# A change to a kernel

A Trainium2 kernel in raw Bass for eight cores. Each change is traced through the code before it is run; then its result is given, and at the end why.

## The inputs

From the reference program:

~~~python
D_MODEL = 1024
BATCH = 4
SEQ = 4096
DEPTH = 1
GRID_W = 64
HEAD_DIM = 64
N_NA_HEADS = D_MODEL // 128
NA_WIDTH = N_NA_HEADS * HEAD_DIM
WIN_H = 8
WIN_W = 16
N_FOURIER_GROUPS = 4
FOURIER_WIDTH = D_MODEL // 2
FOURIER_GROUP_DIM = FOURIER_WIDTH // N_FOURIER_GROUPS
IN_WIDTH = 3 * NA_WIDTH + FOURIER_WIDTH + 2 * D_MODEL
D_FF = 4 * D_MODEL
N_MOD = 6
EPS = 1e-6
def setup_inputs(seed: int = 0) -> dict:
    key = jax.random.key(seed)
    ks = jax.random.split(key, 18)
    f32 = jnp.float32
    def nrm(k, shape, fan_in):
        return jax.random.normal(k, shape, f32) * (fan_in ** -0.5)
    L = DEPTH
    return {
        "x": jax.random.normal(ks[0], (BATCH, SEQ, D_MODEL), f32),
        "c": jax.random.normal(ks[1], (BATCH, D_MODEL), f32),
        "norm1_w": 1.0 + 0.05 * jax.random.normal(ks[2], (L, D_MODEL), f32),
        "norm2_w": 1.0 + 0.05 * jax.random.normal(ks[3], (L, D_MODEL), f32),
        "w_ada": nrm(ks[4], (L, D_MODEL, N_MOD * D_MODEL), D_MODEL) * 0.5,
        "b_ada": 0.02 * jax.random.normal(ks[5], (L, N_MOD * D_MODEL), f32),
        "w_in": nrm(ks[6], (L, D_MODEL, IN_WIDTH), D_MODEL),
        "b_in": 0.02 * jax.random.normal(ks[7], (L, IN_WIDTH), f32),
        "q_norm_w": 1.0 + 0.05 * jax.random.normal(ks[8], (L, HEAD_DIM), f32),
        "k_norm_w": 1.0 + 0.05 * jax.random.normal(ks[9], (L, HEAD_DIM), f32),
        "rpb": 0.1 * jax.random.normal(ks[10], (L, N_NA_HEADS, 2 * WIN_H - 1, 2 * WIN_W - 1), f32),
        "w_na_out": nrm(ks[11], (L, NA_WIDTH, D_MODEL), NA_WIDTH),
        "w_fn_out": nrm(ks[12], (L, FOURIER_WIDTH, D_MODEL), FOURIER_WIDTH),
        "b_fn_out": 0.02 * jax.random.normal(ks[13], (L, D_MODEL), f32),
        "w_o": nrm(ks[14], (L, D_MODEL, D_MODEL), D_MODEL),
        "w_mlp_in": nrm(ks[15], (L, D_MODEL, D_FF), D_MODEL),
        "w_mlp_out": nrm(ks[16], (L, D_FF, D_MODEL), D_FF),
    }
~~~

## The kernel

This version passes the check below. Parts that the changes do not touch are left out, as marked.

~~~python
import contextlib
import numpy as np
import ml_dtypes
import concourse.bass as bass
import concourse.mybir as mybir
from concourse.bass_utils import run_bass_kernel_spmd
F32 = mybir.dt.float32
BF16 = mybir.dt.bfloat16
AF = mybir.ActivationFunctionType
ALU = mybir.AluOpType
AX = mybir.AxisListType
EPS = 1e-6
KB = 1024
ARENA_BYTES = 206 * KB
NEG = -30000.0
LAG = 2
BT_PARTS = (((0, 1280, 256, 256), (256, 128, 256, 512)), ((0, 1408, 128, 256), (128, 128, 384, 512)))
BT_HEAD = 896
ZORD = [0, 32] + list(range(1, 32))
def phase_a_steps():
    qkv = [(kind, idx) for idx in range(4) for kind in "qkv"]
    fold = [x for i in range(8) for x in (qkv[i], ("w", i))] + [("b", 0)] + qkv[8:]
    last = ["q0", "k0", "v0", "q1", "k1", "v1", "q2", "k2", "m0", "q3", "k3", "v2", "K0", "K1", "V0", "K2", "K3", "m1",
            "V1", "v3"]
    groups = [["q0", "q1", "q2", "k0", "q3", "k1", "v0", "k2", "v1", "k3", "v2", "v3"],
              [kind + str(idx) for kind, idx in fold], [kind + str(idx) for kind, idx in qkv], last]
    order = [(g, name) for g, names in enumerate(groups) for name in names]
    base = [[g for g, _ in order].index(i) for i in range(4)]
    inject = {}
    def put(i, *what):
        inject.setdefault(i, []).append(what)
    cost = {"w": 0.2, "b": 0.2, "K": 0.5, "V": 0.5}
    at = [0]
    for _, name in order:
        at.append(at[-1] + cost.get(name[0], 1))
    def ahead(t):
        return max(1, next(i for i, u in enumerate(at) if u >= min(t, at[-1])))
    halo = next(i for i, (_, name) in enumerate(order) if name == "K0")
    due = [(q, at[base[q // 2]] - 2 - 5 * (1 - q % 2)) for q in range(2, 8)] + [(8, at[halo] - 2), (9, at[-1] - 4.5), (10, at[-1])]
    for q, t in due:
        put(ahead(t - 7.5), "S", 2 * q)
        put(ahead(t - 6.5), "S", 2 * q + 1)
        put(ahead(t - 5), "L", q)
        put(ahead(t - 4.2), "D", q)
        if q <= 8:
            put(ahead(t - 1.5), "B", q, 0)
            put(ahead(t), "B", q, 1)
    for h in range(8):
        put(base[2] - 3 + 3 * h, "E", h)
    steps = [("B", 0, 0), ("B", 0, 1), ("B", 1, 0), ("B", 1, 1)]
    pend, seen, j = {}, set(), 0
    for p in range(len(order) + LAG):
        steps += inject.get(p, [])
        if p < len(order):
            g, name = order[p]
# ... lines 56 to 76 left out
        for t, h, at in ((0, 0, 1), (0, 1, 3), (1, 0, 7), (1, 1, 9)):
            fill[b + at].append(("V", M, t, h, 0))
            fill[b + at + 1].append(("V", M, t, h, 1))
        for t, e, at in ((0, 0, 6), (0, 1, 7), (1, 0, 11), (1, 1, 12)):
# ... lines 81 to 91 left out
def build_program():
    nc = bass.Bass("TRN2", target_bir_lowering=False)
    def din(name, shape, dt=F32):
        return nc.dram_tensor(name, list(shape), dt, kind="ExternalInput").ap()
# ... lines 96 to 111 left out
    out_d = nc.dram_tensor("out", [2048, 1024], F32, kind="ExternalOutput").ap()
    S_d = nc.dram_tensor("scr_rows", [64, 64, 512], BF16, kind="Internal").ap()
    S_v = S_d.rearrange("(k h) n c -> k (h n) c", h=2)
    win_v = win_d.rearrange("(kc p) n -> p kc n", p=128)
    wuT_v = wuT_d.rearrange("(g p) n -> p g n", p=128)
    wada_v = wada_d.rearrange("(kc p) n -> p kc n", p=128)
    wna_v = wna_d.rearrange("(a p) n -> p a n", p=128)
# ... lines 119 to 124 left out
    STEPS = phase_a_steps()
    PROJ = [s for s in STEPS if s[0] == "P"]
    NP = len(PROJ)
    QK = [s for s in PROJ if s[5] >= 0]
    NQ = len(QK)
    KJ = [s[5] for s in QK if s[2] == "k"]
    NK = len(KJ)
    EVP = {s[1]: n + 1 for n, s in enumerate(s for s in PROJ if s[5] < 0)}
    FIRST = {kind: min(s[1] for s in PROJ if s[2] == kind) for kind in "qkvwbm"}
    PM = [s[1] for s in PROJ if s[2] == "m"]
    PWB = max(s[1] for s in PROJ if s[2] in "wb")
    ITEMS = [(lp, h) for lp in range(16) for h in range(8)]
    FILL = filler()
    STEPS16 = [(qt, tb) for qt in range(4) for tb in range(4)]
    BEG, END, EVA, EVD = {}, {}, {}, {}
    def use_ends(key, by_act):
        END[key] = len(END) + 1
        if by_act:
            EVA[key] = len(EVA) + 1
        else:
            EVD[key] = len(EVD) + 1
    for it in range(129):
# ... lines 147 to 158 left out
    AT = {n: key for key, n in BEG.items()}
    es = contextlib.ExitStack()
    with es:
        arena = es.enter_context(nc.sbuf_tensor("arena", [128, ARENA_BYTES // 2], BF16))
        PS_all = es.enter_context(nc.psum_tensor("ps_all", [128, 4096], F32))
        def sem(name):
            return es.enter_context(nc.semaphore(name))
        def V(off, shape, dt):
            n = int(np.prod(shape[1:]))
            esz = 2 if dt == BF16 else 4
            off = int(off)
            assert off % 4 == 0 and off + n * esz <= ARENA_BYTES, (off, shape)
            v = arena[0:shape[0], off // 2:(off + n * esz) // 2]
            if dt == F32:
                v = v.bitcast(F32)
            if len(shape) == 3:
                v = v.rearrange("p (a b) -> p a b", a=shape[1])
            elif len(shape) == 4:
                v = v.rearrange("p (a b c) -> p a b c", a=shape[1], b=shape[2])
            return v
        def bank(k):
            return PS_all[:, k * 512:(k + 1) * 512]
        def pair(k):
            return PS_all[:, k * 1024:(k + 1) * 1024]
        def bank_bf(k):
            return bank(k).bitcast(BF16)
        def bc(ap, shape):
            return ap.to_broadcast(list(shape))
# ... lines 187 to 202 left out
        stat = V(2688, [128, 64], F32)
# ... lines 204 to 208 left out
        wada_buf = [V((14 + i * 8) * KB, [128, 8, 512], BF16) for i in range(4)]
        hT_own = V(14 * KB, [128, 8, 2048], BF16)
        qT = V(46 * KB, [128, 4, 2048], BF16)
        kT = V(62 * KB, [128, 4, 2304], BF16)
        hTh = V(80 * KB, [128, 8, 256], BF16)
        Vaug = V(86 * KB, [128, 18, 8, 65], BF16)
        btab = V(105 * KB, [128, 4, 2 * BT_HEAD], BF16)
        btab_h = V(105 * KB, [128, 8, BT_HEAD], BF16)
        Wqkv = [V((131 + i * 8) * KB, [128, 8, 512], BF16) for i in range(3)]
        xs = [V((155 + i * 2) * KB, [128, 1024], BF16) for i in range(4)]
        Wup = V(163 * KB, [128, 8, 512], BF16)
        wuT = V(171 * KB, [128, 4, 1024], BF16)
        wada2 = V(171 * KB, [128, 8, 512], BF16)
        xin = [V((179 + i * 4) * KB, [128, 1024], F32) for i in range(3)]
        junk = V(191 * KB, [128, 1024], BF16)
        kf = [V(o * KB, [128, 512], F32) for o in (193, 195)]
        rstd = [V((199 + i * 2) * KB, [128, 512], F32) for i in range(2)]
        sq = [V((203 + i) * KB, [128, 512], BF16) for i in range(3)]
        attT = V(46 * KB, [128, 4, 2048], BF16)
        tmpS = [V(119 * KB + i * 2560, [128, 1280], BF16) for i in range(2)]
        Pb = [V(193 * KB + i * 2560, [128, 1280], BF16) for i in range(3)]
        att = [V(202 * KB + i * KB, [128, 8, 64], BF16) for i in range(2)]
        rec = [V(204 * KB + i * 32, [128, 8], F32) for i in range(2)]
        Ops = [bank(b)[:, 0:260].rearrange("p (a b) -> p a b", a=4) for b in (3, 4)]
        hTs = [V((131 + i * 4) * KB, [128, 8, 256], BF16) for i in range(2)]
        Vb = [V((80 + i) * KB, [128, 512], BF16) for i in range(4)]
        X1b = [V((139 + i * 2) * KB, [128, 2, 512], BF16) for i in range(2)]
        XC_OFF = [155 * KB, 155 * KB + 2560, 155 * KB + 5120, 187 * KB, 187 * KB + 2560]
# ... lines 237 to 239 left out
        YT = V(80 * KB, [128, 4, 2048], BF16)
        Zv = YT.rearrange("p g (b c l) -> p c (g b) l", b=4, c=64)
        WgA = [V(o * KB, [128, 8, 256], BF16) for o in (171, 175, 163, 167)]
        WgB = [V(o * KB, [128, 8, 256], BF16) for o in (143, 139, 131, 135)]
        Wna = V(147 * KB, [128, 4, 1024], BF16)
# ... lines 245 to 260 left out
        xs2 = [V(o * KB, [128, 1024], BF16) for o in (128, 78, 203, 6)]
        junk2 = V(4 * KB, [128, 1024], BF16)
        aTq = [V((187 + i * 8) * KB, [128, 8, 512], BF16) for i in range(2)]
        sqf = [V(o * KB, [128, 512], F32) for o in (128, 78)]
        s_cst, s_sm, s_gbc = sem("cst_in"), sem("smalls_in"), sem("gbc_in")
        s_wa, s_sc, s_rep = [sem(f"wada_in{i}") for i in range(4)], sem("silu"), sem("silu_rep")
        s_mod, s_m1, s_vk, s_ak = sem("mod1_mm"), sem("mod1_ready"), sem("dve_own"), sem("act_own")
        s_win = {k: sem(f"w{k}_in") for k in "qrkvw"}
        s_ss, s_lnx = sem("x_ss"), sem("x_ln")
        s_x, s_rst, s_xs = [sem(f"x_in{i}") for i in range(3)], sem("x_rstd"), sem("xs_ready")
        s_tp, s_tpe, s_tpa = sem("tp_done"), sem("hT_ready"), sem("hT_ready_act")
        s_pj, s_pe_ev = sem("proj_done"), sem("proj_out")
        s_sq, s_bn, s_ln, s_rs, s_qk, s_kw = sem("qk_sq"), sem("qk_sum"), sem("qk_ln"), sem("qk_rstd"), sem("qk_normed"), sem("k_weighted")
        s_twb, s_bt, s_bte, s_wa2, s_m2 = sem("twb_in"), [sem(f"btab_in{i}") for i in range(8)], sem("btab_exp"), sem("wada2_in"), sem("mod2_ready")
        s_S, s_S5, s_ex, s_P, s_PV = sem("scores"), sem("scores_fifth"), sem("exp"), sem("probs"), sem("pv")
        s_rec, s_fin = sem("att_rec"), sem("att_norm")
        s_mu, s_mA, s_mD = sem("spare_mm"), sem("spare_act"), sem("spare_dve")
        s_x1w, s_xc, s_zB = [sem("x1_out0"), sem("x1_out1")], [sem(f"xc_in{i}") for i in range(5)], sem("z_lower")
        s_wna, s_wg, s_wf, s_wfn = sem("wna_in"), [sem(f"wg_in{i}") for i in range(4)], [sem("wf_in0"), sem("wf_in1")], sem("wfn_ready")
        s_mg, s_sa, s_sb, s_t1, s_t2, s_m = sem("mg_mm"), sem("sig_a"), sem("sig_b"), sem("mg_t1"), sem("mg_t2"), sem("mT_ready")
        s_so, s_wo = [sem("wo_in0"), sem("wo_in1")], sem("wo_ready")
        s_xr, s_C, s_acc = [sem(f"xr_in{i}") for i in range(4)], sem("wo_mm"), sem("acc_x1")
        s_xs2, s_tp2, s_h2 = sem("xs2_ready"), sem("tp2_done"), sem("h2T_ready")
        s_w1 = [sem("w1_in0"), sem("w1_in1")]
        s_st2, s_w2 = [sem("w2_in0"), sem("w2_in1")], sem("w2_ready")
        s_u, s_sqf, s_a, s_d, s_ac2, s_out = sem("up_mm"), sem("up_sq"), sem("up_act"), sem("down_mm"), sem("acc_add"), sem("out_done")
        def spare_free(e, key):
            n = BEG[key]
            if n >= 3:
                old = AT[n - 3]
                if old in EVA:
                    e.wait_ge(s_mA, EVA[old])
                else:
                    e.wait_ge(s_mD, EVD[old])
        def spare(key):
            return bank(5 + BEG[key] % 3)
        def pos(t, jj):
            return 512 * t + 128 * jj if jj < 4 else 1024 + 128 * t
        def zcols(k1):
            return Zv[:, k1:k1 + 1] if k1 in (0, 32) else Zv[:, k1:65 - k1:64 - 2 * k1]
        def pe_program(e):
            def mod2(out, i):
                if i in (0, 1, 6, 7):
                    for kc in range(8):
                        ins = e.matmul(out, lhsT=screp[:, kc, :], rhs=wada2[:, kc, :], start=(kc == 0), stop=(kc == 7))
                else:
                    for cb in range(4):
                        for kc in range(8):
                            ins = e.matmul(out[:, cb:cb + 1], lhsT=wada2[:, kc, cb * 128:(cb + 1) * 128],
                                           rhs=scb[:, kc:kc + 1], start=(kc == 0), stop=(kc == 7))
                return ins
            def transposes(q, half):
                b = 2 * q + half
                tp = bank_bf(b if b < 4 else 0)
                e.wait_ge(s_xs, 2 * q + 2)
                if b >= 4:
                    e.wait_ge(s_tpe, b - 2)
                for k in range(4):
                    for t in range(2):
                        kc = 4 * half + k
                        ins = e.transpose(out=tp[:, k * 256 + t * 128:k * 256 + (t + 1) * 128],
                                          in_=xs[(2 * q + t) % 4][:, kc * 128:(kc + 1) * 128], identity=ident)
                ins.then_inc(s_tp)
# ... lines 324 to 387 left out
            def scores(i):
                lp, h = ITEMS[2 * i]
                c1, hp, nt = max(lp + 2, 3), h // 2, 4 if lp < 2 else 5
                if i >= 1:
                    e.wait_ge(s_ex, i)
                for u in range(nt):
                    for t in range(2):
                        jj = u if t == 1 or nt == 4 else (u - 1) % 5
                        pr = slice(64 * t, 64 * t + 64)
                        if t == 1 and jj == 4:
                            e.wait_ge(s_S5, i - 7)
                        ins = e.matmul(PS_all[:, pos(t, jj):pos(t, jj) + 128],
                                       lhsT=kT[pr, hp, (c1 - jj) * 128:(c1 - jj + 1) * 128],
                                       rhs=qT[pr, hp, lp * 128:(lp + 1) * 128], start=True, stop=True)
                        if t == 0 and jj == 4:
                            ins.then_inc(s_S5)
                ins.then_inc(s_S)
            def att_tp(lp):
                key = ("att", lp)
                e.wait_ge(s_fin, 2 * lp + 2)
                spare_free(e, key)
                tpa = spare(key).bitcast(BF16)
                attf = att[lp % 2].rearrange("p a b -> p (a b)")
                for hp in range(4):
                    ins = e.transpose(out=tpa[:, hp * 128:(hp + 1) * 128], in_=attf[:, hp * 128:(hp + 1) * 128],
                                      identity=ident)
                ins.then_inc(s_mu)
            def fill(f):
                if f[0] == "T":
                    _, M, half = f
                    e.wait_ge(s_xs, 2 * (9 + M) + 2)
                    spare_free(e, f)
                    tp = spare(f).bitcast(BF16)
                    for k in range(4):
                        for t in range(2):
                            kc = 4 * half + k
                            ins = e.transpose(out=tp[:, k * 256 + t * 128:k * 256 + (t + 1) * 128],
                                              in_=xs[(18 + 2 * M + t) % 4][:, kc * 128:(kc + 1) * 128], identity=ident)
                    ins.then_inc(s_mu)
                elif f[0] == "V":
                    _, M, t, h, part = f
                    key = f[:4]
                    if part == 0:
                        if h == 1 and t == 0:
                            e.wait_ge(s_mD, EVD[("T", M, 1)])
                        spare_free(e, key)
                    for kc in range(4 * part, 4 * part + 4):
                        lhsT = hTs[M % 2][:, kc, t * 128:(t + 1) * 128] if h == 1 else hT_own[:, kc, 2 * M + t::16]
                        ins = e.matmul(spare(key), lhsT=lhsT, rhs=Wup[:, kc, :], start=(kc == 0), stop=(kc == 7))
                    if part == 1:
                        ins.then_inc(s_mu)
                elif f[0] == "X":
                    _, M, t, x = f
                    e.wait_ge(s_mA, EVA[("V", M, t, 1)])
                    spare_free(e, f)
                    e.matmul(spare(f), lhsT=frow[0][x], rhs=Vb[2 * t], start=True, stop=False)
                    e.matmul(spare(f), lhsT=frow[1][x], rhs=Vb[2 * t + 1], start=False, stop=True).then_inc(s_mu)
                elif f[0] == "m":
                    e.wait_ge(s_wa2, 16 * (f[1] + 1))
                    spare_free(e, f)
                    mod2(spare(f), f[1]).then_inc(s_mu)
                elif f[0] == "Z":
                    k1 = f[1]
                    c, sl = k1 % 32 // 2, k1 % 2
                    rows = slice(64 if k1 == 32 else 0, 64 if k1 == 0 else 128)
                    if k1 == 0:
                        e.wait_ge(s_twb, 16)
                    if k1 % 2 == 0:
                        e.wait_ge(s_xc[c % 5], 32 * (c // 5 + 1))
                    spare_free(e, f)
                    for g in range(4):
                        gs = slice(g * 128, (g + 1) * 128)
                        zo = spare(f).rearrange("p (t g l) -> p g t l", t=4, g=4)[:, g]
                        ins = e.matmul(zo, lhsT=Xc[c % 5][rows, sl, gs], rhs=Tc[c % 5][rows, sl, :],
                                       start=True, stop=(k1 != 0))
                        if k1 == 0:
                            ins = e.matmul(zo, lhsT=brow[64:65, gs], rhs=twb[64:65, :], start=False, stop=True)
                    ins.then_inc(s_mu)
            e.wait_ge(s_qk, NQ)
            e.wait_ge(s_kw, NK)
            e.wait_ge(s_pe_ev, len(EVP))
            scores(0)
            for it, (lp, h) in enumerate(ITEMS):
                if it % 2 == 0 and it + 2 < 128:
                    scores(it // 2 + 1)
                for f in FILL[it]:
                    fill(f)
                e.wait_ge(s_P, it // 2 + 1)
                if h % 4 == 0 and lp >= 1:
                    e.wait_ge(s_fin, 2 * (lp - 1) + h // 4 + 1)
                c1, nt = max(lp + 2, 3), 4 if lp < 2 else 5
                for jj in range(nt):
                    ins = e.matmul(Ops[h // 4][:, h % 4, :], lhsT=Pb[it // 2 % 3][:, pos(it % 2, jj):pos(it % 2, jj) + 128],
                                   rhs=Vaug[:, c1 - jj, h, :], start=(jj == 0), stop=(jj == nt - 1))
                ins.then_inc(s_PV)
                if h == 3 and lp > 0:
                    att_tp(lp - 1)
            att_tp(15)
            for f in FILL[128]:
                fill(f)
            e.wait_ge(s_ex, 64)
            e.wait_ge(s_wna, 16)
            e.wait_ge(s_wfn, 8)
            e.wait_ge(s_mD, len(EVD))
            for it in range(32):
                oc, tb = it // 4, it % 4
                kb = 4 * (it % 2)
                cols = slice(tb * 512, (tb + 1) * 512)
                oA = slice(oc * 128, (oc + 1) * 128)
                oG = slice((oc % 2) * 128, (oc % 2 + 1) * 128)
                if it % 8 == 0:
                    e.wait_ge(s_wg[it // 8], 32)
                if it >= 2:
                    e.wait_ge(s_t2, it - 1)
                for kc in range(8):
                    e.matmul(bank(kb), lhsT=WgA[oc // 2][:, kc, oG], rhs=hT_own[:, kc, cols], start=(kc == 0), stop=(kc == 7))
                for kc in range(8):
                    e.matmul(bank(kb + 1), lhsT=WgB[oc // 2][:, kc, oG], rhs=hT_own[:, kc, cols], start=(kc == 0),
                             stop=(kc == 7))
                for hp in range(4):
                    e.matmul(bank(kb + 2), lhsT=Wna[:, hp, oA], rhs=attT[:, hp, cols], start=(hp == 0),
                             stop=(hp == 3))
                for gq in range(4):
                    ins = e.matmul(bank(kb + 3), lhsT=Wfn[:, gq, oA], rhs=YT[:, gq, cols], start=(gq == 0),
                                   stop=(gq == 3))
                ins.then_inc(s_mg)
            def tp2(q):
                e.wait_ge(s_xs2, 2 * q + 2)
                for half in range(2):
                    b = 2 * q + half
                    if b >= 2:
                        e.wait_ge(s_h2, b - 1)
                    for k in range(4):
                        for t in range(2):
                            kc = 4 * half + k
                            ins = e.transpose(out=bank_bf(4 + half)[:, k * 256 + t * 128:k * 256 + (t + 1) * 128],
                                              in_=xs2[(2 * q + t) % 4][:, kc * 128:(kc + 1) * 128], identity=ident)
                    ins.then_inc(s_tp2)
            e.wait_ge(s_t2, 31)
            e.wait_ge(s_wo, 8)
            for g in range(16):
# ... lines 529 to 538 left out
                if g == 3:
                    e.wait_ge(s_t2, 32)
                if g >= 3 and g % 2 == 1:
                    tp2((g - 3) // 2)
            def up(i):
# ... lines 544 to 546 left out
                if qt == 0:
                    e.wait_ge(s_h2, 4 * tb + 4)
                for fc in range(8):
                    n = 8 * i + fc
# ... lines 551 to 575 left out
            for i in range(16):
                if i + 1 < 16:
                    up(i + 1)
                if i == 0:
                    e.wait_ge(s_h2, 16)
                down(i)
        def act_program(e):
            own = 0
            def square(n):
                e.wait_ge(s_x[n % 3], 16 * (n // 3 + 1))
                e.activation(out=junk, in_=xin[n % 3], func=AF.Square, accum_out=stat[:, n:n + 1]).then_inc(s_ss)
            def rnorm(q):
                st = stat[:, 2 * q:2 * q + 2]
                e.wait_ge(s_ss, 2 * q + 2)
                e.activation(out=st, in_=st, func=AF.Ln, scale=1.0, bias=eps1k).then_inc(s_lnx)
                e.wait_ge(s_lnx, q + 1)
                e.activation(out=st, in_=st, func=AF.Exp, scale=-0.5).then_inc(s_rst)
            e.wait_ge(s_sm, 16)
            e.activation(out=sc_sb, in_=c_sb, func=AF.Silu).then_inc(s_sc)
            e.wait_ge(s_vk, 1)
            for q in range(2):
                for n in (2 * q, 2 * q + 1):
                    if n >= 1:
                        e.wait_ge(s_ss, n)
                    square(n)
                rnorm(q)
# ... lines 602 to 608 left out
            for s in STEPS:
                if s[0] == "S":
                    e.wait_ge(s_ss, s[1])
                    square(s[1])
                elif s[0] == "L":
# ... lines 614 to 623 left out
                elif s[0] == "Q":
# ... lines 625 to 628 left out
                    if j >= 2:
                        e.wait_ge(s_qk, j - 1)
                    e.activation(out=rs, in_=bank(7)[:, 0:n], func=AF.Ln, scale=1.0, bias=eps64).then_inc(s_ln)
                    e.wait_ge(s_ln, j + 1)
                    e.activation(out=rs, in_=rs, func=AF.Exp, scale=-0.5).then_inc(s_rs)
                elif s[0] == "E":
                    h = s[1]
                    e.wait_ge(s_bt[h], 16)
                    e.activation(out=btab_h[:, h, :], in_=btab_h[:, h, :], func=AF.Exp).then_inc(s_bte)
            def exp(i):
                nk = 1024 if i < 8 else 1280
                e.wait_ge(s_S, i + 1)
                if i >= 2:
                    e.wait_ge(s_P, i - 1)
                e.activation(out=tmpS[i % 2][:, 0:nk], in_=PS_all[:, 0:nk], func=AF.Exp).then_inc(s_ex)
            def fill(f):
                if f[0] == "S":
                    e.wait_ge(s_ss, f[1])
                    square(f[1])
                elif f[0] == "L":
                    rnorm(f[1])
                elif f[0] == "V" and f[4] == 1:
                    _, M, t, h, _ = f
                    e.wait_ge(s_mu, END[f[:4]])
                    if M >= 1:
                        e.wait_ge(s_mu, END[("X", M - 1, t, 1)])
                    e.activation(out=Vb[2 * t + h], in_=spare(f[:4]), func=AF.Copy).then_inc(s_mA)
                elif f[0] == "X" and f[3] == 1:
                    _, M, t, _ = f
                    e.wait_ge(s_mu, END[f])
                    if M >= 1:
                        e.wait_ge(s_x1w[t], 32 * M)
                    e.activation(out=X1b[t][:, 1, :], in_=spare(f), func=AF.Copy).then_inc(s_mA)
                elif f[0] == "Z":
                    k1 = f[1]
                    w = 1 if k1 in (0, 32) else 2
                    zin = spare(f).rearrange("p (b s g l) -> p b s g l", b=2, s=2, l=8)
                    e.wait_ge(s_mu, END[f])
                    if k1 == 0:
                        e.wait_ge(s_PV, 96)
                    e.activation(out=zcols(k1)[64:128], in_=zin[64:128, 1, 0:w], func=AF.Copy).then_inc(s_zB)
            e.wait_ge(s_qk, NQ)
            exp(0)
# ... lines 672 to 678 left out
            for it in range(32):
                oc, kb, st = it // 4, 4 * (it % 2), it % 2
                e.wait_ge(s_mg, it + 1)
                if it >= 2:
                    e.wait_ge(s_t2, it - 1)
                e.activation(out=sa[st], in_=bank(kb), func=AF.Sigmoid, bias=bin_pp[:, 16 + oc:17 + oc],
                             scale=1.0).then_inc(s_sa)
# ... lines 686 to 688 left out
            for g in range(16):
                st = stat[:, 40 + g:41 + g]
                e.wait_ge(s_acc, g + 1)
                e.activation(out=junk2, in_=acc[g], func=AF.Square, accum_out=st).then_inc(s_ak)
                own += 1
                e.wait_ge(s_ak, own)
                e.activation(out=st, in_=st, func=AF.Ln, scale=1.0, bias=eps1k).then_inc(s_ak)
                own += 1
                e.wait_ge(s_ak, own)
                e.activation(out=st, in_=st, func=AF.Exp, scale=-0.5).then_inc(s_ak)
                own += 1
                e.wait_ge(s_ak, own)
                if g >= 4:
                    e.wait_ge(s_tp2, 2 * ((g - 4) // 2) + 2)
                e.activation(out=xs2[g % 4], in_=acc[g], func=AF.Copy, scale=st).then_inc(s_xs2)
            for n in range(128):
                e.wait_ge(s_u, n + 1)
                if n >= 2:
                    e.wait_ge(s_a, n - 1)
                e.activation(out=sqf[n % 2], in_=bank(n % 4), func=AF.Square).then_inc(s_sqf)
        def dve_program(e):
            own = 0
# ... lines 711 to 715 left out
            e.tensor_scalar(out=n1w32, in0=n1w, scalar1=32.0, scalar2=None, op0=ALU.mult)
            e.tensor_scalar(out=n2w32, in0=n2w, scalar1=32.0, scalar2=None, op0=ALU.mult)
            e.tensor_copy(out=bu_bf, in_=bin_pp[:, 12:16]).then_inc(s_vk)
            own += 1
            e.wait_ge(s_sc, 1)
            e.tensor_copy(out=scb, in_=sc_sb)
            e.tensor_copy(out=screp, in_=bc(sc_sb.unsqueeze(2), [128, 8, 128])).then_inc(s_rep)
            def scale_x(q):
                e.wait_ge(s_rst, q + 1)
                if q >= 11:
                    e.wait_ge(s_mu, END[("T", q - 11, 1)])
                elif q >= 2:
                    e.wait_ge(s_tp, 2 * (q - 2) + 2)
                for n in (2 * q, 2 * q + 1):
                    e.tensor_scalar(out=xs[n % 4], in0=xin[n % 3], scalar1=stat[:, n:n + 1], scalar2=None,
                                    op0=ALU.mult).then_inc(s_xs)
            scale_x(0)
            scale_x(1)
            e.wait_ge(s_mod, 1)
            e.tensor_tensor(out=ppx[:, 0:16], in0=bank(7)[:, 0:16], in1=bada_pp[:, 0:16], op=ALU.add).then_inc(s_vk)
            own += 1
            e.wait_ge(s_vk, own)
            e.scalar_tensor_tensor(out=gs1, in0=ppx[:, 8:16], scalar=1.0, in1=n1w32, op0=ALU.add,
                                   op1=ALU.mult).then_inc(s_m1)
            e.wait_ge(s_m1, 1)
            def mod2(out, i, signal):
                sec, half = (4 + i) // 2, (4 + i) % 2
                if sec in (2, 5):
                    dst = (gate1_bc if sec == 2 else gate2_bc)[:, half * 512:(half + 1) * 512]
                    if i == 0:
                        e.wait_ge(s_gbc, 32)
                    e.tensor_tensor(out=dst, in0=out, in1=dst, op=ALU.add).then_inc(signal)
                else:
                    c0 = (sec - 1) * 8 + half * 4
                    e.tensor_tensor(out=ppx[:, c0:c0 + 4], in0=out[:, 0:4],
                                    in1=bada_pp[:, sec * 8 + half * 4:sec * 8 + half * 4 + 4], op=ALU.add).then_inc(signal)
            for s in STEPS:
# ... lines 753 to 768 left out
                elif s[0] == "P":
# ... lines 770 to 774 left out
                    if kind == "v":
                        e.tensor_copy(out=Vaug[:, 4 * o + idx, :, 0:64],
                                      in_=bank(k).rearrange("p (a b) -> p a b", a=8)).then_inc(s_pe_ev)
                    elif kind == "w":
                        e.tensor_copy(out=Wup[:, idx, :], in_=bank(k)).then_inc(s_pe_ev)
                    elif kind == "b":
                        e.tensor_copy(out=brow[64:65, :], in_=bank(k)[64:65, :]).then_inc(s_pe_ev)
                    else:
                        mod2(bank(k), idx, s_pe_ev)
# ... lines 784 to 798 left out
            def probs(i):
                lp, h = ITEMS[2 * i]
                S, P, tab = tmpS[i % 2], Pb[i % 3], btab[:, h // 2]
                e.wait_ge(s_ex, i + 1)
                if i < 4:
                    e.wait_ge(s_bte, h + 2)
# ... lines 805 to 815 left out
            def att_rec(lp, half):
                hs = slice(half * 4, half * 4 + 4)
                e.wait_ge(s_PV, 8 * lp + 4 * half + 4)
                if lp >= 2:
                    e.wait_ge(s_fin, 2 * lp - 2)
                e.reciprocal(out=rec[lp % 2][:, hs], in_=Ops[half][:, :, 64]).then_inc(s_rec)
            def att_norm(lp, half):
                hs = slice(half * 4, half * 4 + 4)
                e.wait_ge(s_rec, 2 * lp + half + 1)
                if lp >= 2 and half == 0:
                    e.wait_ge(s_mu, END[("att", lp - 2)])
                e.tensor_tensor(out=att[lp % 2][:, hs, :], in0=Ops[half][:, :, 0:64],
                                in1=bc(rec[lp % 2][:, hs].unsqueeze(2), [128, 4, 64]), op=ALU.mult).then_inc(s_fin)
            def att_out(lp):
                key = ("att", lp)
                e.wait_ge(s_mu, END[key])
                e.tensor_tensor(out=attT[:, :, lp * 128:(lp + 1) * 128],
                                in0=spare(key).bitcast(BF16)[:, 0:512].rearrange("p (a b) -> p a b", a=4),
                                in1=bc(bin_pp[:, 8:12].unsqueeze(2), [128, 4, 128]), op=ALU.add).then_inc(s_mD)
            def fill(f):
                if f[0] == "T":
                    _, M, half = f
                    tp = spare(f).bitcast(BF16)
                    e.wait_ge(s_mu, END[f])
                    if half == 0:
                        if M >= 2:
                            e.wait_ge(s_mu, END[("V", M - 2, 1, 1)])
                        else:
                            e.wait_ge(s_pj, NP)
                    for k in range(4):
                        kc = 4 * half + k
                        ins = e.tensor_scalar(out=hTs[M % 2][:, kc, :], in0=tp[:, k * 256:(k + 1) * 256],
                                              scalar1=gs1[:, kc:kc + 1], scalar2=sh1[:, kc:kc + 1], op0=ALU.mult,
                                              op1=ALU.add)
                    ins.then_inc(s_mD)
                elif f[0] == "D":
                    scale_x(f[1])
                elif f[0] == "X" and f[3] == 0:
                    _, M, t, _ = f
                    e.wait_ge(s_mu, END[f])
                    if M >= 1:
                        e.wait_ge(s_x1w[t], 32 * M)
                    e.tensor_copy(out=X1b[t][:, 0, :], in_=spare(f)).then_inc(s_mD)
                elif f[0] == "m":
                    e.wait_ge(s_mu, END[f])
                    mod2(spare(f), f[1], s_mD)
                elif f[0] == "Z":
                    k1 = f[1]
                    w = 1 if k1 in (0, 32) else 2
                    zin = spare(f).rearrange("p (b s g l) -> p b s g l", b=2, s=2, l=8)
                    e.wait_ge(s_zB, ZORD.index(k1) + 1)
                    e.tensor_copy(out=zcols(k1)[0:65], in_=zin[0:65, 0, 0:w]).then_inc(s_mD)
                elif f[0] == "F":
                    r = f[1]
                    e.wait_ge(s_wf[r % 2], 32 * (r // 2 + 1))
                    e.scalar_tensor_tensor(out=Wfn[:, r // 2, (r % 2) * 512:(r % 2 + 1) * 512], in0=stgb[r % 2], scalar=svec,
                                           in1=stga[r % 2], op0=ALU.mult, op1=ALU.add).then_inc(s_wfn)
# ... lines 873 to 897 left out
            for it in range(32):
                oc, kb, st = it // 4, 4 * (it % 2), it % 2
                e.wait_ge(s_sa, it + 1)
                if it >= 2:
                    e.wait_ge(s_m, it - 1)
                e.tensor_tensor(out=t1[st], in0=bank(kb + 2), in1=sa[st], op=ALU.mult).then_inc(s_t1)
                e.wait_ge(s_sb, it + 1)
                e.scalar_tensor_tensor(out=t2[st].rearrange("p (l c) -> p l c", l=8),
                                       in0=bank(kb + 3).rearrange("p (c l) -> p l c", l=8),
                                       scalar=bfn_pp[:, oc:oc + 1], in1=sbg[st].rearrange("p (l c) -> p l c", l=8),
                                       op0=ALU.add, op1=ALU.mult).then_inc(s_t2)
            e.wait_ge(s_m2, 1)
            def h2(q):
                for half in range(2):
                    b = 2 * q + half
                    e.wait_ge(s_tp2, b + 1)
                    for k in range(4):
                        kc = 4 * half + k
                        ins = e.tensor_scalar(out=h2T[:, kc, q * 256:(q + 1) * 256],
                                              in0=bank_bf(4 + half)[:, k * 256:(k + 1) * 256],
                                              scalar1=gs2[:, kc:kc + 1], scalar2=sh2[:, kc:kc + 1], op0=ALU.mult,
                                              op1=ALU.add)
                    ins.then_inc(s_h2)
# ... lines 921 to 926 left out
            def relu2(i):
                if i >= 2:
                    e.wait_ge(s_d, 8 * (i - 1))
                for fc in range(8):
                    n = 8 * i + fc
                    e.wait_ge(s_sqf, n + 1)
                    e.scalar_tensor_tensor(out=aTq[i % 2][:, fc, :], in0=bank(n % 4), scalar=0.0, in1=sqf[n % 2],
                                           op0=ALU.is_gt, op1=ALU.mult).then_inc(s_a)
            relu2(0)
            h2(7)
            for i in range(16):
# ... lines 938 to 940 left out
                for tl in range(4):
                    for half in range(2):
# ... lines 943 to 945 left out
                        if qt >= 1 and tl == 0 and half == 0:
                            e.wait_ge(s_ac2, 8 * (i - 4) + 8)
                        e.tensor_tensor(out=acc[g][:, hc], in0=bank(4 + n % 4), in1=acc[g][:, hc], op=ALU.add).then_inc(s_ac2)
        def pool_program(e):
            for nb in range(4):
                e.dma_start(out=wada_buf[nb], in_=wada_v[:, :, nb * 512:(nb + 1) * 512]).then_inc(s_wa[nb], 16)
            for i in range(2):
                e.dma_start(out=Wqkv[0][:, :, 256 * i:256 * i + 256],
                            in_=win_v[:, :, 256 * i:256 * i + 256]).then_inc(s_win["qr"[i]], 16)
            for i, kind in ((1, "k"), (2, "v")):
                for hf in range(2):
                    ks = slice(4 * hf, 4 * hf + 4)
                    e.dma_start(out=Wqkv[i][:, ks, :], in_=win_v[:, ks, i * 512:(i + 1) * 512]).then_inc(s_win[kind], 16)
            def wada2_in(i):
                e.dma_start(out=wada2, in_=wada_v[:, :, (4 + i) * 512:(5 + i) * 512]).then_inc(s_wa2, 16)
            for s in STEPS:
# ... lines 962 to 977 left out
                        wada2_in(1 + PM.index(p - 1))
                elif s[0] == "Q" and s[1] in KJ:
                    j = s[1]
                    i, (_, p, _, idx, o, _, _) = KJ.index(j), QK[j]
                    n = 512 if o < 4 else 256
                    e.wait_ge(s_qk, j + 1)
                    e.tensor_scalar(out=kT[:, idx, o * 512:o * 512 + n], in0=kf[i % 2][:, 0:n], scalar1=kw8, scalar2=None,
                                    op0=ALU.mult).then_inc(s_kw)
            e.wait_ge(s_pj, NP)
            e.dma_start(out=Wna, in_=wna_v).then_inc(s_wna, 16)
            e.dma_start(out=WgB[0], in_=win_v[:, :, 3072:3328]).then_inc(s_wg[0], 16)
            e.wait_ge(s_qk, NQ)
            e.dma_start(out=twb[64:65, :], in_=twb_d).then_inc(s_twb, 16)
            for i in range(3, 8):
                e.wait_ge(s_mu, END[("m", i - 1)])
                wada2_in(i)
            e.wait_ge(s_mu, END[("m", 7)])
            for i in range(2):
                e.dma_start(out=WgA[i], in_=win_v[:, :, 2048 + 256 * i:2304 + 256 * i]).then_inc(s_wg[i], 16)
            e.wait_ge(s_mu, END[("V", 7, 1, 1)])
            e.wait_ge(s_x1w[0], 32 * 8)
            e.wait_ge(s_x1w[1], 32 * 8)
            e.wait_ge(s_xc[15 % 5], 32 * (15 // 5 + 1))
            for i in range(1, 4):
                if i >= 2:
                    e.dma_start(out=WgA[i], in_=win_v[:, :, 2048 + 256 * i:2304 + 256 * i]).then_inc(s_wg[i], 16)
                e.dma_start(out=WgB[i], in_=win_v[:, :, 3072 + 256 * i:3328 + 256 * i]).then_inc(s_wg[i], 16)
            e.wait_ge(s_PV, 128)
            e.wait_ge(s_mD, len(EVD))
            nwo = 0
            for it in range(32):
                e.wait_ge(s_t1, it + 1)
                e.wait_ge(s_t2, it + 1)
                e.tensor_tensor(out=mT[:, it // 4, (it % 4) * 512:(it % 4 + 1) * 512], in0=t1[it % 2], in1=t2[it % 2],
                                op=ALU.add).then_inc(s_m)
# ... lines 1013 to 1016 left out
            def w1(qt):
                for kc in range(8):
                    e.dma_start(out=W1q[qt % 2][:, kc, :],
                                in_=w1_v[:, kc, qt * 1024:(qt + 1) * 1024]).then_inc(s_w1[qt % 2], 16)
            def w2(qt, fc):
                i = qt * 8 + fc
                e.wait_ge(s_st2[i % 2], 16 * (i // 2 + 1))
                e.tensor_tensor(out=W2q[qt % 2][:, fc, :], in0=stg2[i % 2], in1=gate2_bc, op=ALU.mult).then_inc(s_w2)
# ... lines 1025 to 1033 left out
                w1(qt)
                if qt >= 2:
                    e.wait_ge(s_d, 32 * (qt - 1))
                for fc in range(8):
                    w2(qt, fc)
        def sp_program(e):
            e.dma_start(out=smalls, in_=smalls_d).then_inc(s_sm, 16)
            e.dma_start(out=cst, in_=cst_d).then_inc(s_cst, 16)
            def x_in(n):
                if n >= 3:
                    e.wait_ge(s_xs, n - 2)
                src = x_d[n * 128:(n + 1) * 128, :] if n < 18 else xcol_v[n - 18]
                e.dma_start(out=xin[n % 3], in_=src).then_inc(s_x[n % 3], 16)
            for n in range(18):
                if n == 4:
                    e.wait_ge(s_wa[3], 16)
                x_in(n)
            e.dma_start(out=gate1_bc, in_=bada_d[:, 2048:3072].partition_broadcast(128)).then_inc(s_gbc, 16)
            e.dma_start(out=gate2_bc, in_=bada_d[:, 5120:6144].partition_broadcast(128)).then_inc(s_gbc, 16)
            for n in range(18, 24):
                x_in(n)
            def rows_out(M, t):
                e.wait_ge(s_mD, EVD[("X", M, t, 0)])
                e.wait_ge(s_mA, EVA[("X", M, t, 1)])
                for c in range(2):
                    e.dma_start(out=S_d[:, 2 * M + t + 16 * c::32, :],
                                in_=X1b[t][64 * c:64 * c + 64]).then_inc(s_x1w[t], 16)
            def wfn_in(r):
                if r >= 2:
                    e.wait_ge(s_wfn, r - 1)
                cs = slice((r % 2) * 512, (r % 2 + 1) * 512)
                e.dma_start(out=stga[r % 2], in_=wfna_v[:, r // 2, cs]).then_inc(s_wf[r % 2], 16)
                e.dma_start(out=stgb[r % 2], in_=wfnb_v[:, r // 2, cs]).then_inc(s_wf[r % 2], 16)
            def cols_in(c):
                i = c % 5
                if c >= 5:
                    e.wait_ge(s_mu, END[("Z", 2 * (c - 5) + 1)])
                e.dma_start(out=Xc[i], in_=S_v[2 * c:2 * c + 2].rearrange("k p c -> p k c")).then_inc(s_xc[i], 16)
                e.dma_start(out=Tc[i].rearrange("p a b -> p (a b)"), in_=tw_d[c]).then_inc(s_xc[i], 16)
# ... lines 1073 to 1079 left out
            rows_out(5, 1)
            e.wait_ge(s_xs, 34)
            for r in range(8):
                wfn_in(r)
# ... lines 1084 to 1095 left out
            def w2_in(i):
                if i >= 2:
                    e.wait_ge(s_w2, i - 1)
                e.dma_start(out=stg2[i % 2], in_=w2_v[:, i, :]).then_inc(s_st2[i % 2], 16)
# ... lines 1100 to 1118 left out
            def _(e):
                pe_program(e)
            @block.scalar
            def _(e):
                act_program(e)
            @block.vector
            def _(e):
                dve_program(e)
            @block.gpsimd
            def _(e):
                pool_program(e)
            @block.sync
            def _(e):
                sp_program(e)
    return nc
def _rows(hf):
    return np.arange(64) if hf == 0 else np.arange(63, -1, -1)
def _bias_tables(rpb, hf):
    R = _rows(hf)
# ... lines 1138 to 1156 left out
_DFT_CACHE = {}
def _dft_tables(hf):
    if hf in _DFT_CACHE:
        return _DFT_CACHE[hf]
    R = _rows(hf)
# ... lines 1162 to 1191 left out
def _pp(v, n):
    return np.ascontiguousarray(np.asarray(v, np.float32).reshape(n, 128).T)
_NC_CACHE = {}
def make_in_maps(inputs):
# ... lines 1196 to 1222 left out
    qkw = np.stack([np.tile(f("q_norm_w")[0], 2), np.tile(f("k_norm_w")[0], 2)], axis=1)
    btabs = [_bias_tables(rpb, hf) for hf in range(2)]
    in_maps = []
    for core in range(8):
        b, hf = core // 2, core % 2
        R = _rows(hf)
# ... lines 1229 to 1241 left out
def assemble(results, dtype=np.float32):
    out = np.empty((4, 4096, 1024), dtype)
    for core in range(8):
        b, hf = core // 2, core % 2
        R = _rows(hf)[:32]
        o = np.asarray(results[core]["out"]).reshape(32, 64, 1024)
        out[b].reshape(64, 64, 1024)[R] = o
    return out
def kernel(**inputs):
    if "nc" not in _NC_CACHE:
        _NC_CACHE["nc"] = build_program()
    nc = _NC_CACHE["nc"]
    in_maps = make_in_maps(inputs)
    res = run_bass_kernel_spmd(nc, in_maps, core_ids=list(range(8)))
    return assemble(res.results)
~~~

## The check

Each version is built for the chip and then run in the instruction-level simulator with its race detector on. The run must end, and the outputs must be finite and agree with the reference within bounds. A version can fail by a data race, a semaphore race, a deadlock, NaN or inf, wrong values, a read of memory that it has not written, or a refusal by the build. The simulator fills memory that was never written with NaN and refuses most reads of bytes that still belong to an earlier tile.

## Change 1, to the kernel above

~~~diff
--- before.py
+++ after.py
@@ -36,14 +36,14 @@
     def ahead(t):
         return max(1, next(i for i, u in enumerate(at) if u >= min(t, at[-1])))
     halo = next(i for i, (_, name) in enumerate(order) if name == "K0")
-    due = [(q, at[base[q // 2]] - 2 - 5 * (1 - q % 2)) for q in range(2, 8)] + [(8, at[halo] - 2), (9, at[-1] - 4.5), (10, at[-1])]
+    due = [(q, at[base[q // 2]] - 2 - 5 * (1 - q % 2)) for q in range(2, 8)] + [(8, at[halo] - 2), (9, at[-1] - 2), (10, at[-1] + 3)]
     for q, t in due:
-        put(ahead(t - 7.5), "S", 2 * q)
-        put(ahead(t - 6.5), "S", 2 * q + 1)
-        put(ahead(t - 5), "L", q)
-        put(ahead(t - 4.2), "D", q)
+        put(ahead(t - 8.5), "S", 2 * q)
+        put(ahead(t - 7.5), "S", 2 * q + 1)
+        put(ahead(t - 6.5), "L", q)
+        put(ahead(t - 5.5), "D", q)
         if q <= 8:
-            put(ahead(t - 1.5), "B", q, 0)
+            put(ahead(t - 2.6), "B", q, 0)
             put(ahead(t), "B", q, 1)
     for h in range(8):
         put(base[2] - 3 + 3 * h, "E", h)
@@ -219,7 +219,7 @@
         Wup = V(163 * KB, [128, 8, 512], BF16)
         wuT = V(171 * KB, [128, 4, 1024], BF16)
         wada2 = V(171 * KB, [128, 8, 512], BF16)
-        xin = [V((179 + i * 4) * KB, [128, 1024], F32) for i in range(3)]
+        xin = [V(o * KB, [128, 1024], F32) for o in (179, 183, 187, 124)]
         junk = V(191 * KB, [128, 1024], BF16)
         kf = [V(o * KB, [128, 512], F32) for o in (193, 195)]
         rstd = [V((199 + i * 2) * KB, [128, 512], F32) for i in range(2)]
@@ -267,7 +267,7 @@
         s_mod, s_m1, s_vk, s_ak = sem("mod1_mm"), sem("mod1_ready"), sem("dve_own"), sem("act_own")
         s_win = {k: sem(f"w{k}_in") for k in "qrkvw"}
         s_ss, s_lnx = sem("x_ss"), sem("x_ln")
-        s_x, s_rst, s_xs = [sem(f"x_in{i}") for i in range(3)], sem("x_rstd"), sem("xs_ready")
+        s_x, s_rst, s_xs = [sem(f"x_in{i}") for i in range(4)], sem("x_rstd"), sem("xs_ready")
         s_tp, s_tpe, s_tpa = sem("tp_done"), sem("hT_ready"), sem("hT_ready_act")
         s_pj, s_pe_ev = sem("proj_done"), sem("proj_out")
         s_sq, s_bn, s_ln, s_rs, s_qk, s_kw = sem("qk_sq"), sem("qk_sum"), sem("qk_ln"), sem("qk_rstd"), sem("qk_normed"), sem("k_weighted")
@@ -463,6 +463,18 @@
                         if k1 == 0:
                             ins = e.matmul(zo, lhsT=brow[64:65, gs], rhs=twb[64:65, :], start=False, stop=True)
                     ins.then_inc(s_mu)
+            def gates(it):
+                oc, tb, kb = it // 4, it % 4, 4 * (it % 2)
+                cols = slice(tb * 512, (tb + 1) * 512)
+                oG = slice((oc % 2) * 128, (oc % 2 + 1) * 128)
+                if it % 8 == 0:
+                    e.wait_ge(s_wg[it // 8], 32)
+                if it >= 2:
+                    e.wait_ge(s_t2, it - 1)
+                for g, Wg in enumerate((WgA, WgB)):
+                    for kc in range(8):
+                        e.matmul(bank(kb + g), lhsT=Wg[oc // 2][:, kc, oG], rhs=hT_own[:, kc, cols], start=(kc == 0),
+                                 stop=(kc == 7))
             e.wait_ge(s_qk, NQ)
             e.wait_ge(s_kw, NK)
             e.wait_ge(s_pe_ev, len(EVP))
@@ -472,6 +484,9 @@
                     scores(it // 2 + 1)
                 for f in FILL[it]:
                     fill(f)
+                if it == 126:
+                    e.wait_ge(s_ex, 64)
+                    gates(0)
                 e.wait_ge(s_P, it // 2 + 1)
                 if h % 4 == 0 and lp >= 1:
                     e.wait_ge(s_fin, 2 * (lp - 1) + h // 4 + 1)
@@ -485,7 +500,6 @@
             att_tp(15)
             for f in FILL[128]:
                 fill(f)
-            e.wait_ge(s_ex, 64)
             e.wait_ge(s_wna, 16)
             e.wait_ge(s_wfn, 8)
             e.wait_ge(s_mD, len(EVD))
@@ -494,16 +508,8 @@
                 kb = 4 * (it % 2)
                 cols = slice(tb * 512, (tb + 1) * 512)
                 oA = slice(oc * 128, (oc + 1) * 128)
-                oG = slice((oc % 2) * 128, (oc % 2 + 1) * 128)
-                if it % 8 == 0:
-                    e.wait_ge(s_wg[it // 8], 32)
-                if it >= 2:
-                    e.wait_ge(s_t2, it - 1)
-                for kc in range(8):
-                    e.matmul(bank(kb), lhsT=WgA[oc // 2][:, kc, oG], rhs=hT_own[:, kc, cols], start=(kc == 0), stop=(kc == 7))
-                for kc in range(8):
-                    e.matmul(bank(kb + 1), lhsT=WgB[oc // 2][:, kc, oG], rhs=hT_own[:, kc, cols], start=(kc == 0),
-                             stop=(kc == 7))
+                if it >= 1:
+                    gates(it)
                 for hp in range(4):
                     e.matmul(bank(kb + 2), lhsT=Wna[:, hp, oA], rhs=attT[:, hp, cols], start=(hp == 0),
                              stop=(hp == 3))
@@ -582,8 +588,8 @@
         def act_program(e):
             own = 0
             def square(n):
-                e.wait_ge(s_x[n % 3], 16 * (n // 3 + 1))
-                e.activation(out=junk, in_=xin[n % 3], func=AF.Square, accum_out=stat[:, n:n + 1]).then_inc(s_ss)
+                e.wait_ge(s_x[n % 4], 16 * (n // 4 + 1))
+                e.activation(out=junk, in_=xin[n % 4], func=AF.Square, accum_out=stat[:, n:n + 1]).then_inc(s_ss)
             def rnorm(q):
                 st = stat[:, 2 * q:2 * q + 2]
                 e.wait_ge(s_ss, 2 * q + 2)
@@ -727,7 +733,7 @@
                 elif q >= 2:
                     e.wait_ge(s_tp, 2 * (q - 2) + 2)
                 for n in (2 * q, 2 * q + 1):
-                    e.tensor_scalar(out=xs[n % 4], in0=xin[n % 3], scalar1=stat[:, n:n + 1], scalar2=None,
+                    e.tensor_scalar(out=xs[n % 4], in0=xin[n % 4], scalar1=stat[:, n:n + 1], scalar2=None,
                                     op0=ALU.mult).then_inc(s_xs)
             scale_x(0)
             scale_x(1)
@@ -984,14 +990,14 @@
                     e.tensor_scalar(out=kT[:, idx, o * 512:o * 512 + n], in0=kf[i % 2][:, 0:n], scalar1=kw8, scalar2=None,
                                     op0=ALU.mult).then_inc(s_kw)
             e.wait_ge(s_pj, NP)
-            e.dma_start(out=Wna, in_=wna_v).then_inc(s_wna, 16)
-            e.dma_start(out=WgB[0], in_=win_v[:, :, 3072:3328]).then_inc(s_wg[0], 16)
             e.wait_ge(s_qk, NQ)
             e.dma_start(out=twb[64:65, :], in_=twb_d).then_inc(s_twb, 16)
             for i in range(3, 8):
                 e.wait_ge(s_mu, END[("m", i - 1)])
                 wada2_in(i)
             e.wait_ge(s_mu, END[("m", 7)])
+            e.dma_start(out=WgB[0], in_=win_v[:, :, 3072:3328]).then_inc(s_wg[0], 16)
+            e.dma_start(out=Wna, in_=wna_v).then_inc(s_wna, 16)
             for i in range(2):
                 e.dma_start(out=WgA[i], in_=win_v[:, :, 2048 + 256 * i:2304 + 256 * i]).then_inc(s_wg[i], 16)
             e.wait_ge(s_mu, END[("V", 7, 1, 1)])
@@ -1040,10 +1046,10 @@
             e.dma_start(out=smalls, in_=smalls_d).then_inc(s_sm, 16)
             e.dma_start(out=cst, in_=cst_d).then_inc(s_cst, 16)
             def x_in(n):
-                if n >= 3:
-                    e.wait_ge(s_xs, n - 2)
+                if n >= 4:
+                    e.wait_ge(s_xs, n - 3)
                 src = x_d[n * 128:(n + 1) * 128, :] if n < 18 else xcol_v[n - 18]
-                e.dma_start(out=xin[n % 3], in_=src).then_inc(s_x[n % 3], 16)
+                e.dma_start(out=xin[n % 4], in_=src).then_inc(s_x[n % 4], 16)
             for n in range(18):
                 if n == 4:
                     e.wait_ge(s_wa[3], 16)
~~~

### Trace

1. Hunks, in order.
   - `phase_a_steps`: the due times of q=9 and 10, and the leads of S, L, D and B half 0.
   - `xin`: a fourth slot at 124 KB, 4 KB long.
   - `s_x`: four semaphores.
   - New `gates(it)`: banks kb and kb+1, WgA, WgB, `hT_own`, waits on `s_wg` and `s_t2`.
   - In iteration 126: `s_ex` 64, then `gates(0)`.
   - `e.wait_ge(s_ex, 64)` removed before the merge loop.
   - Merge loop: the gate matmuls become `gates(it)` for it >= 1.
   - `square` and `scale_x`: index n % 4.
   - Pool: WgB[0] and Wna loads move behind m7, WgB first.
   - `x_in`: four slots, `s_xs` n - 3.

2. Schedule: does S stay in order of n? ACT does `e.wait_ge(s_ss, s[1])` before `square(s[1])`, so an S out of order would stall for ever. The group bases are indices 0, 12, 33, 45 with costs 0, 12, 25.8, 37.8. K0 is index 57 at 49.8, and the end is index 65 at 54.8. The due times for q=2..10 are 5, 10, 18.8, 23.8, 30.8, 35.8, 47.8, 52.8, 57.8.
   - S pairs land at 1,1; 2,3; 11,12; 17,19; 30,31; 35,36; 47,48; 52,53; and 57, then 58 or 59 by float rounding. This is monotone.
   - L lands at 1, 4, 13, 21, 32, 37, 49, 54, 60 or 61.
   - D lands at 1, 5, 15, 23, 33, 38, 50, 55, 62 or 63.
   - Within each q the order is S, S, L, D, and equal positions keep the order of the puts. All positions are below 65 plus LAG, so none is dropped.

3. Does D ever precede the transposes that free its xs slots? `scale_x` waits `s_tp` for 2*(q-2)+2, that is, B(q-2, 1). B half 1 lands at 5, 10, 23, 31, 39, 43, 55 for q=2..8. D4 at 15 follows 5, D5 at 23 follows 10, D8 at 50 follows 39, D9 at 55 follows 43, and D10 at 62 follows 55. Every wait points to an earlier step.

4. B half 0 moves to 3, 8, 19, 27, 36, 41, 53. Each follows its own D (1, 5, 15, 23, 33, 38, 50), which supplies `s_xs` 2q+2. Half 1 stays at its due time, so no projection gets its columns later than before. `transposes` keeps its `s_tpe` wait, which protects bank 0 from an early rewrite. The evacuation lines and lines 56 to 76 are left out.

5. x slots: can tile n overwrite a tile still in use? `x_in(n)` waits `s_xs` >= n-3, which is tile n-4 scaled on DVE. That scaling followed `s_rst`, which followed the square of the same tile. Tile 3 goes unguarded into an empty slot. Tile 4 waits for 1, tile 17 for 14, tile 33 for 30. `square(n)` waits 16*(n//4+1) on `s_x[n % 4]`: tile 3 waits 16, tile 4 waits 32 on slot 0, tile 33 waits 144 on slot 1. One DMA is in flight per semaphore, so a count of 16 means the whole tile landed, as the Trainium skill's DMA page requires.

6. Does the relaxed wait ever point forward? S20 at 57 needs `s_xs` 17, supplied by D8 at 50. S12 at 30 needs 9, supplied by D4 at 15. Going from three slots to four only weakens the SP wait. The later `x_in` calls for the attention phase are partly left out, but they run through the same function.

7. Bytes 124 to 128 KB: who else lives there? btab is 4*1792*2 = 14336 bytes, so 105 to 119 KB. tmpS is two times 2560 bytes, 119 to exactly 124 KB. xs2[0] and sqf[0] start at 128, Wqkv and hTs at 131. Among printed buffers the range is free. Lines 187 to 202, 204 to 208, 237 to 239 and 245 to 260 are left out; an overlap there is not established. The `wfn_in` staging loads sit behind `e.wait_ge(s_xs, 34)`, by which time all 34 x tiles have been read.

8. Slot rotation changes which tiles use 187 KB, shared with Xc[3] and Xc[4]. The last tile in xin[2] becomes 30, where it was 32. The last users of slots 0 and 1 are tiles 32 and 33, again covered by the 34 count where that wait is printed.

9. `gates(0)` in iteration 126: are banks 0 and 1 free? Scores write columns 0 to 1279, banks 0 to 2. `scores(63)` is issued at it=124, and at 126 the test `it + 2 < 128` is false. The only later use before the merge would be exp(63)'s read, and `e.wait_ge(s_ex, 64)` now stands just before the gates. That wait also proves the scores' 64-row tiles complete before full-row matmuls write those banks. Ops are banks 3 and 4, the spares 5 to 7.

10. Does the new wait deadlock? The next line waits `s_P` for 64, and `probs(63)` itself waits `s_ex` 64, so the old program needed the same count at this point. The new requirement is `s_wg[0]` >= 32. Pool gives that after `END[("m", 7)]`, with no wait between it and the loads of WgB[0], Wna and WgA[0]. The danger would be m7 in FILL[127] or FILL[128]. The filler lines that place m are left out. Pool's next wait is V(7), whose rows must reach DRAM before the Z fills read them back, which suggests an early m7 but does not prove it.

11. Results of `gates(0)` until the merge: nothing printed writes banks 0 and 1 between. Iteration 127, `att_tp(15)` and FILL[128] use Ops and spares. Merge it=0 skips the gates and its last matmul increments `s_mg`; the skill's TensorE page states matmuls complete in program order, so that increment covers the gates.

12. Merge it=1 writes banks 4 to 7. Still in front are `s_mD` len(EVD) and `att_tp(15)`'s `s_fin` 32; ACT's Z reads are covered because DVE's Z copy waits `s_zB`. At it=2 `gates` waits `s_t2` 1 before reusing bank 0, and at 31 it waits 30, as the removed lines did. `s_wg` is checked at 0, 8, 16, 24. `oG` is local to `gates`; `oA` and `cols` remain defined.

13. Moved loads: WgB[0] at 143 to 147 and Wna at 147 to 155 still follow `s_pj` NP, which frees Wqkv. Their readers wait `s_wg[0]` 32 and `s_wna` 16. Later loading cannot expose an unwritten read.

14. No fault follows from the printed lines. The riskiest new access is the early write of banks 0 and 1, closed by `e.wait_ge(s_ex, 64)`; the remaining doubts are the unseen allocations near 124 KB and the unseen place of m7. The forecast is a pass.

Verdict before the run: it passes the check (chance of passing: 86 in 100).

### Result

The version passed the check. It also gave the right result on a Trainium2 chip.

## Why change 1 passed

A near version deadlocked:

~~~text
DeadlockException: Deadlock detected!
simulate(): machine quiescent with 5 timeline(s) still parked — deadlock:
  Core 0: ACT waits for an instruction of its own.
  Core 0: ACT is stuck at I-7430 (EventSemaphore, just before kernel.py:592): x_ss (Sem118) is 17 and must be >= 18. ACT I-7432 (Activation, kernel.py:592) would add 1, but comes 2 instructions after this wait, on the same engine; 16 more instructions would add to it.
[cut]
~~~

From that version to this one:

~~~diff
--- before.py
+++ after.py
@@ -37,5 +37,5 @@
         return max(1, next(i for i, u in enumerate(at) if u >= min(t, at[-1])))
     halo = next(i for i, (_, name) in enumerate(order) if name == "K0")
-    due = [(q, at[base[q // 2]] - 2 - 5 * (1 - q % 2)) for q in range(2, 8)] + [(8, at[halo] - 2), (9, at[-1] - 7), (10, at[-1] - 1)]
+    due = [(q, at[base[q // 2]] - 2 - 5 * (1 - q % 2)) for q in range(2, 8)] + [(8, at[halo] - 2), (9, at[-1] - 2), (10, at[-1] + 3)]
     for q, t in due:
         put(ahead(t - 8.5), "S", 2 * q)
~~~

The place that could most easily have broken is the order of the x squares on ACT. Each `("S", n)` step runs `e.wait_ge(s_ss, s[1])`, and `square(n)` adds one to `s_ss`. That code sets the rule: on this one in-order engine the S steps must be issued in rising n, or ACT waits for an increment that stands behind its own wait.

The line that keeps it is the `due` list, `(9, at[-1] - 2), (10, at[-1] + 3)`. With `at[-1]` 54.8 and K0 at 49.8, q=8 is due at 47.8 and q=9 at 52.8. S16 and S17 land at positions 47 and 48, S18 and S19 at 52 and 53, S20 at 57 and S21 at 58 or 59.

The near version had `(9, at[-1] - 7)`, also 47.8. `ahead(t - 8.5)` then put S16 and S18 both at 47, and S17 with S19 at 48, so S18 was issued before S17. The message agrees: `x_ss` is 17 (squares 0 to 16) and must be 18. I-7432, two instructions later, is likely square 18 itself. The 16 further increments are those of tile 17 and tiles 19 to 33.

The early gate matmuls on banks 0 and 1 are held behind `e.wait_ge(s_ex, 64)`.

The trace in hindsight. The forecast was right. Step 2 decided it: it named the `s_ss` wait as the one that stalls if S is out of order, and its positions recount correctly (47,48; 52,53; 57, then 58 or 59). Steps 3, 4 and 6 close the other waits that the moved steps touch, and step 9 closes the early use of banks 0 and 1.



Step 4 noted left-out evacuation lines, step 7 left-out allocations near 124 KB, step 8 partly unseen waits on the later x slots, and step 10 the unseen place of m7. The simulator pass settles the deadlock doubt about m7 and shows no overlap at 124 KB that the check could detect; the separate chip run gave the right result.

To carry over. When due times in a generated issue schedule change, recompute the position of every step whose wait counts its predecessors on the same in-order engine, and check that two neighbouring blocks never get the same due time and interleave.
